# A change to a kernel

A Trainium2 kernel in Tile. Each change is traced through the code before it is run; then its result is given, and at the end why.

## The reference

~~~python
import jax, jax.numpy as jnp
from jax import lax
import numpy as np
D_MODEL = 1024
BATCH = 1
SEQ = 512
DEPTH = 1
GRID_W = 64
EPS = 1e-6
NEG_INF = -1e30
NA_HEADS = 8
NA_HEAD_DIM = 64
NA_WIN_H = 8
NA_WIN_W = 16
NA_QBLOCK_W = 16
NA_BAND_W = NA_QBLOCK_W + NA_WIN_W
NA_WIDTH = NA_HEADS * NA_HEAD_DIM
MLA_HEADS = 8
MLA_QK_NOPE = 64
MLA_QK_ROPE = 32
MLA_V_DIM = 64
MLA_Q_LORA = 256
MLA_KV_LORA = 128
MLA_QBLOCK = 128
MLA_WIDTH = MLA_HEADS * MLA_V_DIM
ROPE_THETA = 10000.0
MIX_WIDTH = NA_WIDTH + MLA_WIDTH
D_IN = 3 * NA_WIDTH + MLA_Q_LORA + MLA_KV_LORA + MLA_QK_ROPE
D_FF = 2816
kernel_name = "hybrid_na_mla_macaron_block"
def rms_norm(x, g):
    xf = x.astype(jnp.float32)
    y = xf * lax.rsqrt(jnp.mean(xf * xf, axis=-1, keepdims=True) + EPS)
    return (y * g.astype(jnp.float32)).astype(x.dtype)
def swiglu(h, w_gu, w_down):
    gate, up = jnp.split(h @ w_gu, 2, axis=-1)
    return (jax.nn.silu(gate) * up) @ w_down
def grid_rope_tables(seq):
    t = jnp.arange(seq)
    row = (t // GRID_W).astype(jnp.float32)
    col = (t % GRID_W).astype(jnp.float32)
    n_freq = MLA_QK_ROPE // 4
    inv_freq = 1.0 / (ROPE_THETA ** (jnp.arange(n_freq, dtype=jnp.float32) / n_freq))
    ang = jnp.concatenate([row[:, None] * inv_freq[None, :], col[:, None] * inv_freq[None, :]], axis=-1)
    return jnp.cos(ang), jnp.sin(ang)
def apply_rope(x, cos, sin):
    xf = x.astype(jnp.float32)
    x1, x2 = jnp.split(xf, 2, axis=-1)
    return jnp.concatenate([x1 * cos - x2 * sin, x2 * cos + x1 * sin], axis=-1).astype(x.dtype)
def neighbourhood_attention(q, k, v, rpb):
    B, S, H, D = q.shape
    R = S // GRID_W
    KH = min(NA_WIN_H, R)
    NCB = GRID_W // NA_QBLOCK_W
    rows = jnp.arange(R)
    row_start = jnp.clip(rows - KH // 2, 0, R - KH)
    key_rows = row_start[:, None] + jnp.arange(KH)
    c0 = jnp.arange(NCB) * NA_QBLOCK_W
    band_start = jnp.clip(c0 - NA_WIN_W // 2, 0, GRID_W - NA_BAND_W)
    key_cols = band_start[:, None] + jnp.arange(NA_BAND_W)
    q_cols = c0[:, None] + jnp.arange(NA_QBLOCK_W)
    win_start = jnp.clip(q_cols - NA_WIN_W // 2, 0, GRID_W - NA_WIN_W)
    kc = key_cols[:, None, :]
    col_mask = (kc >= win_start[..., None]) & (kc < win_start[..., None] + NA_WIN_W)
    row_off = key_rows - rows[:, None] + (NA_WIN_H - 1)
    col_off = jnp.clip(kc - q_cols[:, :, None] + (NA_WIN_W - 1), 0, 2 * NA_WIN_W - 2)
    bias = rpb.astype(jnp.float32)[:, row_off[:, None, None, :, None], col_off[None, :, :, None, :]]
    bias = bias.transpose(1, 2, 0, 3, 4, 5)
    bias = jnp.where(col_mask[:, None, :, None, :], bias, NEG_INF)
    qg = q.reshape(B, R, NCB, NA_QBLOCK_W, H, D)
    ridx = key_rows[:, None, :, None]
    cidx = key_cols[None, :, None, :]
    kg = k.reshape(B, R, GRID_W, H, D)[:, ridx, cidx]
    vg = v.reshape(B, R, GRID_W, H, D)[:, ridx, cidx]
    s = jnp.einsum('brnqhd,brnijhd->brnhqij', qg, kg).astype(jnp.float32) * (D ** -0.5)
    s = s + bias[None]
    sh = s.shape
    p = jax.nn.softmax(s.reshape(sh[:-2] + (sh[-2] * sh[-1],)), axis=-1).reshape(sh)
    o = jnp.einsum('brnhqij,brnijhd->brnqhd', p.astype(v.dtype), vg)
    return o.reshape(B, S, H * D)
def latent_attention(c_q, c_kv, k_rope, q_norm_g, w_uq, kv_norm_g, w_ukv, cos, sin):
    B, S, _ = c_q.shape
    H = MLA_HEADS
    q = (rms_norm(c_q, q_norm_g) @ w_uq).reshape(B, S, H, MLA_QK_NOPE + MLA_QK_ROPE)
    q_nope, q_rot = jnp.split(q, [MLA_QK_NOPE], axis=-1)
    kv = (rms_norm(c_kv, kv_norm_g) @ w_ukv).reshape(B, S, H, MLA_QK_NOPE + MLA_V_DIM)
    k_nope, v = jnp.split(kv, [MLA_QK_NOPE], axis=-1)
    q_rot = apply_rope(q_rot, cos[:, None, :], sin[:, None, :])
    k_rot = apply_rope(k_rope, cos, sin)
    scale = (MLA_QK_NOPE + MLA_QK_ROPE) ** -0.5
    nqb = S // MLA_QBLOCK
    def block(args):
        qn, qr = args
        s = (jnp.einsum('bqhd,bkhd->bhqk', qn, k_nope)
             + jnp.einsum('bqhd,bkd->bhqk', qr, k_rot)).astype(jnp.float32) * scale
        p = jax.nn.softmax(s, axis=-1)
        return jnp.einsum('bhqk,bkhd->bqhd', p.astype(v.dtype), v)
    qn_b = q_nope.reshape(B, nqb, MLA_QBLOCK, H, MLA_QK_NOPE).swapaxes(0, 1)
    qr_b = q_rot.reshape(B, nqb, MLA_QBLOCK, H, MLA_QK_ROPE).swapaxes(0, 1)
    o = lax.map(block, (qn_b, qr_b))
    return o.swapaxes(0, 1).reshape(B, S, H * MLA_V_DIM)
def setup_inputs(seed: int = 0) -> dict:
    key = jax.random.key(seed)
    ks = iter(jax.random.split(key, 32))
    def w(shape, fan_in):
        return jax.random.normal(next(ks), shape, jnp.float32) * (fan_in ** -0.5)
    def gain(n):
        return 1.0 + 0.05 * jax.random.normal(next(ks), (DEPTH, n), jnp.float32)
    L = DEPTH
    return {
        "x": jax.random.normal(next(ks), (BATCH, SEQ, D_MODEL), jnp.float32),
        "ffn1_pre_g": gain(D_MODEL),
        "ffn1_w_gu": w((L, D_MODEL, 2 * D_FF), D_MODEL),
        "ffn1_w_down": w((L, D_FF, D_MODEL), D_FF),
        "ffn1_post_g": gain(D_MODEL),
        "mix_pre_g": gain(D_MODEL),
        "w_in": w((L, D_MODEL, D_IN), D_MODEL),
        "na_rpb": 0.1 * jax.random.normal(next(ks), (L, NA_HEADS, 2 * NA_WIN_H - 1, 2 * NA_WIN_W - 1), jnp.float32),
        "mla_q_norm_g": gain(MLA_Q_LORA),
        "mla_w_uq": w((L, MLA_Q_LORA, MLA_HEADS * (MLA_QK_NOPE + MLA_QK_ROPE)), MLA_Q_LORA),
        "mla_kv_norm_g": gain(MLA_KV_LORA),
        "mla_w_ukv": w((L, MLA_KV_LORA, MLA_HEADS * (MLA_QK_NOPE + MLA_V_DIM)), MLA_KV_LORA),
        "na_out_norm_g": gain(NA_WIDTH),
        "mla_out_norm_g": gain(MLA_WIDTH),
        "w_out": w((L, MIX_WIDTH, D_MODEL), MIX_WIDTH),
        "mix_post_g": gain(D_MODEL),
        "ffn2_pre_g": gain(D_MODEL),
        "ffn2_w_gu": w((L, D_MODEL, 2 * D_FF), D_MODEL),
        "ffn2_w_down": w((L, D_FF, D_MODEL), D_FF),
        "ffn2_post_g": gain(D_MODEL),
    }
def reference(x, ffn1_pre_g, ffn1_w_gu, ffn1_w_down, ffn1_post_g, mix_pre_g, w_in, na_rpb,
              mla_q_norm_g, mla_w_uq, mla_kv_norm_g, mla_w_ukv, na_out_norm_g, mla_out_norm_g,
              w_out, mix_post_g, ffn2_pre_g, ffn2_w_gu, ffn2_w_down, ffn2_post_g):
    B, S, _ = x.shape
    cos, sin = grid_rope_tables(S)
    split_at = [NA_WIDTH, 2 * NA_WIDTH, 3 * NA_WIDTH,
                3 * NA_WIDTH + MLA_Q_LORA, 3 * NA_WIDTH + MLA_Q_LORA + MLA_KV_LORA]
    h = x
    for l in range(DEPTH):
        f = swiglu(rms_norm(h, ffn1_pre_g[l]), ffn1_w_gu[l], ffn1_w_down[l])
        h = h + 0.5 * rms_norm(f, ffn1_post_g[l])
        z = rms_norm(h, mix_pre_g[l]) @ w_in[l]
        q_na, k_na, v_na, c_q, c_kv, k_rope = jnp.split(z, split_at, axis=-1)
        hs = (B, S, NA_HEADS, NA_HEAD_DIM)
        o_na = neighbourhood_attention(q_na.reshape(hs), k_na.reshape(hs), v_na.reshape(hs), na_rpb[l])
        o_mla = latent_attention(c_q, c_kv, k_rope, mla_q_norm_g[l], mla_w_uq[l],
                                 mla_kv_norm_g[l], mla_w_ukv[l], cos, sin)
        mixed = jnp.concatenate([rms_norm(o_na, na_out_norm_g[l]),
                                 rms_norm(o_mla, mla_out_norm_g[l])], axis=-1) @ w_out[l]
        h = h + rms_norm(mixed, mix_post_g[l])
        f = swiglu(rms_norm(h, ffn2_pre_g[l]), ffn2_w_gu[l], ffn2_w_down[l])
        h = h + 0.5 * rms_norm(f, ffn2_post_g[l])
    return h
_drawn_inputs = setup_inputs
def setup_inputs(seed=0):
    import zlib
    import numpy as np
    out = dict(_drawn_inputs(seed))
    spreads = {}
    factors = {'ffn2_post_g': 3.595}
    for name, (base, spread) in spreads.items():
        noise = np.random.default_rng([zlib.crc32(name.encode()), seed]).standard_normal(out[name].shape)
        drawn = base * np.exp(spread * noise) if base else spread * noise
        out[name] = __import__('jax').numpy.asarray(drawn.astype(out[name].dtype))
    for name, factor in factors.items():
        out[name] = (out[name] * factor).astype(out[name].dtype)
    return out
~~~

## The kernel

This version passes the check below. Parts that the changes do not touch are left out, as marked.

~~~python
import math
from bisect import bisect_left, bisect_right
from contextlib import ExitStack
from heapq import heapify, heappop, heappush
import numpy as np
import concourse.bass as bass
import concourse.tile as tile
from concourse import mybir
from concourse._compat import with_exitstack
F32 = mybir.dt.float32
F32R = mybir.dt.float32r
AF = mybir.ActivationFunctionType
ALU = mybir.AluOpType
AX = mybir.AxisListType
P = 128
D = 1024
S = 512
NT = S // P
KD = D // P
FF = 2816
NFC = FF // P
GW = 64
GR = 8
EPS = 1e-6
NH = 8
TAIL = 4
class Ring:
    def __init__(self, items):
        self.items = items
        self.i = 0
    def get(self):
        r = self.items[self.i % len(self.items)]
        self.i += 1
        return r
class Plan:
    ahead, margin = 250, 0
    TAIL = {"ACT": 95, "DVE": 75, "POOL": 45, "PE": 176}
    LAG = {"ACT": 60, "DVE": 50, "POOL": 85, "PE": 120, "SP": 60}
    def __init__(self, tc):
        self.tc, self.ops, self.maps = tc, [], {}
        nc = tc.nc
        self.engines = {"ACT": nc.scalar, "DVE": nc.vector, "POOL": nc.gpsimd, "PE": nc.tensor, "SP": nc.sync}
    def engine(self, name):
        plan = self
        class Engine:
            def __getattr__(self, op):
                return lambda *a, **k: plan.add(name, op, a, k)
        return Engine()
    @staticmethod
    def runs(x):
        name, ap = x.tensor.name, [list(d) for d in x.ap]
        kind = name.rsplit("_", 1)[0]
        if kind in ("h1", "h2", "gd0", "gd1"):
            n = math.prod(c for _, c in ap)
            return [((kind, 0), [(x.offset, x.offset + n)])]
        if kind not in ("m32", "memr", "psum"):
            return []
        pitch, parts = ap[0]
        p0, o = divmod(x.offset, pitch)
        runs = [(o, o + 1)]
        for step, c in sorted(ap[1:], key=lambda d: abs(d[0])):
# ... lines 62 to 67 left out
            else:
                runs = sorted((a + step * i, b + step * i) for i in range(c) for a, b in runs)
        if kind == "psum":
            return [((kind, 0), sorted({(a // 512 * 512, (b + 511) // 512 * 512) for a, b in runs}))]
        halves = [i for i in range(2) if p0 < 64 * i + 64 and p0 + parts > 64 * i]
        return [((kind, i), runs) for i in halves]
    def touch(self, n, key, lo, hi, write, deps):
# ... lines 75 to 80 left out
        for i in range(bisect_left(starts, lo), bisect_left(starts, hi)):
            w, readers = pieces[i]
            if w is not None and w != n:
                deps.add(w)
            if write:
                deps.update(r for r in readers if r != n)
                pieces[i] = (n, ())
            elif not readers or readers[-1] != n:
                pieces[i] = (w, readers + (n,))
    def add(self, eng, op, a, k):
        is_ap = lambda x: hasattr(x, "ap") and hasattr(x, "offset")
        outs = [x for x in (*a[:1], k.get("out"), k.get("accum_out")) if x is not None and is_ap(x)]
        ins = [x for x in (*a[1:], *(v for n, v in k.items() if n not in ("out", "accum_out"))) if is_ap(x)]
        n, deps = len(self.ops), set()
        for x in ins:
            for key, runs in self.runs(x):
                for lo, hi in runs:
                    self.touch(n, key, lo, hi, key[0] == "psum", deps)
        for x in outs:
            for key, runs in self.runs(x):
                for lo, hi in runs:
                    self.touch(n, key, lo, hi, True, deps)
        cols = max(math.prod(c for _, c in list(x.ap)[1:]) for x in outs[:1] + ins)
        kind = lambda x: x.tensor.name.rsplit("_", 1)[0]
        size = math.prod(c for _, c in list(outs[0].ap))
        big = [x for x in ins if math.prod(c for _, c in list(x.ap)[1:]) > 1]
        in_sb = sum(kind(x) != "psum" for x in big)
        tail, lock, dma = self.TAIL.get(eng, 0), False, 0
        if op == "dma_start":
            run = min(list(x.ap)[-1][1] for x in (outs[0], ins[0]))
            dma = 4 * size / (300 if run >= 1024 else 280 if run >= 512 else 230 if run >= 256 else 180 if run >= 128 else 60)
            busy, tail = (330 if eng == "SP" else 400 if eng == "ACT" else 1000), 0
        elif eng == "PE":
            busy = max(109, (cols + 32) / 2.4) * (1 + (op == "matmul" and a[1].dtype == F32))
            tail += cols / 2.4 - busy
        else:
            fix, per = {"ACT": (190, 0.834) if in_sb else (132, 0.872), "DVE": (140, 1.045), "POOL": (90, 1.0)}[eng]
            if ALU.pow in a:
                fix, per = 390, 160
            elif eng == "POOL" and in_sb > 1:
                fix, per = (130, 2.2) if cols > 256 else (300, 1.2)
            fix += 90 * (AF.Exp in a) + 1280 * (cols == 1 and (AF.Exp in a or AF.Silu in a)) + 45 * (op == "scalar_tensor_tensor")
            if k.get("accum_out") is not None:
                fix += 195 if eng == "ACT" else 75
            busy = fix + per * cols - tail
            in_psum = sum(kind(x) == "psum" for x in big + outs)
            lock = in_sb > 1 or in_sb and (eng == "POOL" or not in_psum and eng == "DVE")
        self.ops.append((eng, op, a, k, deps, busy, tail, lock, dma))
    def place(self, prio, back):
        ops, n = self.ops, len(self.ops)
        left, after = self.left[back][:], self.after[back]
# ... lines 132 to 141 left out
        while done < n:
# ... lines 143 to 146 left out
            p, i = ready[e][0]
            if e != "PE" and e != "SP" and soon[e]:
                c = min(((q, s, j) for s, q, j in soon[e] if s < t + max(min(ops[i][5], self.ahead), 0 if e != "POOL" else ops[i][5]/2)), default=(p, 0, i))
                if c[0] < p - self.margin:
                    p, i = c[0], c[2]
# ... lines 152 to 157 left out
            if lk:
                s = max(s, lock)
                lock = s + busy
            if e == "PE" and not back:
                if s > idle + 1900:
                    warm = s + 3400
# ... lines 164 to 168 left out
            if xfer:
# ... lines 170 to 174 left out
                else:
# ... lines 176 to 178 left out
                    if e != "SP":
                        end = min(end, x + 2 * xfer + 500)
                    if e != "POOL":
                        landed = landed[1:] + [end]
                        free["SP"] = max(free["SP"], landed[0], dma - 4000)
# ... lines 184 to 202 left out
        self.after = f, b
# ... lines 204 to 215 left out
def r_(ap):
    return ap.bitcast(F32R)
@with_exitstack
def hybrid_block(ctx, tc, A, out):
    nc = tc.nc
    plan = Plan(tc)
    ACT, DVE, POOL, PE, SP = (plan.engine(e) for e in ("ACT", "DVE", "POOL", "PE", "SP"))
    NCOL, N32 = 53184, 14144
    sb = ctx.enter_context(tc.tile_pool(name="sb", bufs=1))
    pp = ctx.enter_context(tc.tile_pool(name="pp", bufs=1, space=bass.MemoryType.PSUM))
    dp = ctx.enter_context(tc.tile_pool(name="dp", bufs=1, space=bass.MemoryType.DRAM))
    m32 = sb.tile([P, N32], F32, name="m32")
    mem = sb.tile([P, NCOL - N32], F32R, name="memr").bitcast(F32)
    at = [0, 0]
    psum = pp.tile([P, 8 * 512], F32, name="psum")
    h1 = dp.tile([S, D], F32, name="h1")
    h2 = dp.tile([S, D], F32, name="h2")
    gd = [dp.tile([NFC * P, S], F32, name=f"gd{i}") for i in range(2)]
    def bank(i, n=512):
        return psum[:, i * 512 : i * 512 + n]
    def new(n):
        at[0] += n
        assert at[0] <= N32
        return m32[:, at[0] - n : at[0]]
    def newr(n):
        at[1] += n
        assert at[1] <= NCOL - N32
        return mem[:, at[1] - n : at[1]]
    ident = new(P)
    tokt = new(NT * 64).rearrange("p (n c) -> p n c", n=NT)
    gout = new(8)
    ones = new(2)
    ors = [new(8) for _ in range(2)]
    nhalf = new(1)
    zero = new(1)
    stat = Ring([new(8) for _ in range(24)])
    raws = Ring([new(1024) for _ in range(3)])
    his = Ring([newr(1024) for _ in range(4)])
# ... lines 254 to 256 left out
    def cut(n, k, o=0):
        return Ring([scr[:, o + i * n : o + (i + 1) * n] for i in range(k)])
# ... lines 259 to 261 left out
    gbs = Ring([gbuf[:, :1024], gbuf[:, 1024:]])
    hall = new(4096)
    h = [hall[:, n * 1024 : (n + 1) * 1024] for n in range(NT)]
    tbl = h[3][:, 512:]
    mask = h[2][:, 512:768]
    tts = [new(1024)]
    R0 = at[1]
    def reg(o, n):
        assert R0 + o + n <= NCOL - N32
        return mem[:, R0 + o : R0 + o + n]
    xb = [0, 4096]
    def xt(k, t0, t1):
        out = []
        for a in range(2):
            o = a * 2048 + k * 256
            if t1 <= 256 or t0 >= 256:
                out.append(reg(xb[t0 // 256] + o + t0 % 256, t1 - t0))
            else:
                v = reg(xb[0] + o, 256)
                out.append(bass.AP(tensor=v.tensor, offset=v.offset, ap=[v.ap[0], [xb[1] - xb[0], 2], [1, 256]]))
        return out
    DVE.memset(nhalf, -0.5)
    DVE.memset(ones, 1.0)
    DVE.memset(zero, 0.0)
    def load_g(name, n=1024):
        t = gbs.get()
        v = A[name]
        SP.dma_start(t[:, :n], bass.AP(tensor=v.tensor, offset=v.offset, ap=[[0, P], [1, n]]))
        return t
    def split(dst_hi, dst_lo, src, eng=DVE):
        ACT.copy(r_(dst_hi), src)
        eng.tensor_tensor(r_(dst_lo), src, dst_hi, ALU.subtract)
    def fetch(src, n=1024):
        raw = raws.get()[:, :n]
        SP.dma_start(raw, src)
        return raw
    def load_w(src, n=1024, eng=DVE, raw=None, to=None):
        raw = fetch(src, n) if raw is None else raw
        hi, lo = to or (his.get()[:, :n], los.get()[:, :n])
        split(hi, lo, raw, eng)
        return hi, lo
    def mm(ps, a, b, start, stop):
        return PE.matmul(ps, r_(a), r_(b), start=start, stop=stop, skip_group_check=True)
    def mm3(ps, a, b, start, stop):
        mm(ps, a[0], b[0], start, False)
        mm(ps, a[0], b[1], False, False)
        mm(ps, a[1], b[0], False, stop)
    def rstd(ms, st=stat):
        r = st.get()[:, 0:1]
        POOL.tensor_tensor(r, ms, nhalf, ALU.pow)
        return r
    def row_rms(src, scratch, scale, eps, st=stat):
        s = st.get()
        ACT.activation(scratch, src, AF.Square, scale=scale, accum_out=s[:, 0:1])
        DVE.tensor_scalar(s[:, 1:2], s[:, 0:1], eps, None, ALU.add)
        return rstd(s[:, 1:2], st)
    def norm(n, g, t=None, sq=None, st=stat):
        t = tmps.get() if t is None else t
        r = row_rms(h[n], t if sq is None else sq, 1.0 / 32, EPS, st)
        DVE.scalar_tensor_tensor(t, h[n], r, g, ALU.mult, ALU.mult)
        return t
    def put_xT(n, t, banks, raw=None):
        for hf in range(2):
            b = bank(banks[hf])
            for k in range(4):
                kk = hf * 4 + k
                PE.transpose(b[:, k * P : (k + 1) * P], t[:, kk * P : (kk + 1) * P], ident)
            bv = b.rearrange("p (k t) -> p k t", k=4)
            d = [
# ... lines 331 to 338 left out
    def ffn(w_gu, w_dn, gpost, on_tile, L, first, resid, mid_tile=None, rs=None):
# ... lines 340 to 342 left out
        def load_gu(c):
            for u in range(2):
                i = 2 * c + u
                hi, lo = load_w(w_gu[i], **L["own"].get(i, {}))
                ws[c, u] = (hi.rearrange("p (k j) -> p k j", k=KD), lo.rearrange("p (k j) -> p k j", k=KD))
        def gate_up(cs, spans, nxt):
            pb = {(c, u): bank((4 + 2 * c + u) % 8) for c in cs for u in range(2)}
            for i, (t0, t1) in enumerate(spans):
                for c in cs:
                    order = [(k, u) for u in range(2) for k in range(KD)]
                    for k, u in sorted(order) if c in by_k else order:
                        wh, wl = ws[c, u]
                        mm3(pb[c, u][:, t0:t1], (wh[:, k, :], wl[:, k, :]), xt(k, t0, t1),
                            k == 0 and i == 0, k == KD - 1 and i == len(spans) - 1)
            nxt()
            for c in cs:
# ... lines 359 to 362 left out
                else:
                    DVE.tensor_tensor(sil, pb[c, 0], rs, ALU.mult)
                    ACT.activation(sil, sil, AF.Silu)
                    DVE.tensor_tensor(sil, sil, rs, ALU.mult)
                DVE.tensor_tensor(g, pb[c, 1], sil, ALU.mult)
                SP.dma_start(gdr[c], g)
        sums, sets = L["sums"], L["sets"]
# ... lines 370 to 372 left out
        A_ = {}
        def operands(c):
# ... lines 375 to 385 left out
            lo = lambda i, j: m[:, 3584 + 512 * i : 3584 + 512 * j]
            eng = DVE if c < direct + 2 else POOL
            eng.tensor_tensor(S1, a21, a22, ALU.add)
            split(hi(0, 2), lo(0, 2), rg)
            eng.tensor_tensor(S2, S1, a11, ALU.subtract)
# ... lines 391 to 397 left out
        def winograd(c):
            b0 = (4 * c) % 8
            al, be, ga, de = (bank(b0 + i) for i in range(4))
            l, r = slice(0, 256), slice(256, 512)
            B = L["B"]
            def prod(ps, i, b):
                ah, al_ = A_[c][i]
                bh, bl = (v.rearrange("p (k t) -> p k t", k=4) for v in B[b])
                for k in range(4):
                    ks = slice(k * P, k * P + P)
                    mm3(ps, (ah[:, ks], al_[:, ks]), (bh[:, k, :], bl[:, k, :]), k == 0, k == 3)
# ... lines 409 to 418 left out
            G, U = gates.get(), ups.get()
# ... lines 420 to 422 left out
            ACT.copy(p1, al[:, l])
            DVE.tensor_tensor(pair(G[:, l], u2), two(be), twice(p1), ALU.add)
            DVE.tensor_tensor(two(u34), two(ga), twice(u2), ALU.add)
            ACT.activation(G[:, l], G[:, l], AF.Silu)
            DVE.tensor_tensor(ga[:, r], ga[:, r], u34[:, l], ALU.add)
            DVE.tensor_tensor(de, de, u34, ALU.add)
            ACT.activation(G[:, r], de[:, r], AF.Silu)
            swap = lambda x: bass.AP(tensor=x.tensor, offset=x.offset + 256, ap=[x.ap[0], [-256, 2], [1, 256]])
            up = psum[:, (b0 + 2) * 512 + 256 : (b0 + 3) * 512 + 256]
            DVE.tensor_tensor(swap(U), two(up), swap(G), ALU.mult)
            SP.dma_start(gdr[c], U)
        def after(c):
            if 0 < c < direct - 1:
                load_gu(c + 1)
            for f in steps.get(c, ()):
                f()
            if c == direct - 1:
                operands(direct)
# ... lines 441 to 459 left out
        def load_gT(c):
            raw = half_g.get()
            SP.dma_start(raw, gdr[c])
            m = slots[c]
            gT[c] = (m[:, :512], m[:, 512:])
            split(m[:, :512], m[:, 512:], raw)
        half_g = Ring([gbuf[:, 1024:1536], gbuf[:, 1536:], tts[0][:, :512], tts[0][:, 512:]])
        def down(c, n, w, first, last, hfs=(0, 1)):
            t = slice(n * P, (n + 1) * P)
            for (a, b) in ((0, 0), (0, 1), (1, 0)):
                for hf in hfs:
                    mm(bank(2 * n + hf), gT[c][a][:, t], w[b][:, hf * 512 : hf * 512 + 512],
                       first and a + b == 0, last and a == 1)
        g = load_g(gpost)
# ... lines 474 to 493 left out
        for n in range(NT):
            s = stat.get()
            t = ts.get()
            for hf in range(2):
# ... lines 498 to 500 left out
                if hf == 0 and mid_tile:
                    mid_tile(n)
                f = bank(2 * n + hf)
                ACT.activation(sqs.get(), f, AF.Square, scale=1.0 / 16, accum_out=s[:, hf : hf + 1])
                if hf:
                    DVE.tensor_scalar(s[:, 2:3], s[:, 0:1], s[:, 1:2], 4 * EPS, ALU.add, ALU.add)
                DVE.tensor_tensor(t[:, c], f, g[:, c], ALU.mult)
            r = rstd(s[:, 2:3])
            for hf in range(2):
                c = slice(hf * 512, hf * 512 + 512)
                DVE.scalar_tensor_tensor(h[n][:, c], t[:, c], r, h[n][:, c], ALU.mult, ALU.add)
            on_tile(n, t)
    def wino_steps(x, B, like):
        at = {"11": (0, 0), "21": (1, 0), "22": (1, 1), "T1": (0, 0), "T2": (1, 1), "T3": (0, 1), "T4": (1, 0)}
        def put(name):
            return lambda: split(like(B[name][0]), like(B[name][1]), x(*at[name]))
        def less(eng, a, b, out):
            return lambda: eng.tensor_tensor(x(*out), x(*a), x(*b), ALU.subtract)
        sums = {
            "T1": less(DVE, (0, 1), (0, 0), (0, 0)), "T3": less(DVE, (1, 1), (0, 1), (0, 1)),
            "T2": less(DVE, (1, 1), (0, 0), (1, 1)), "T4": less(DVE, (1, 0), (1, 1), (1, 0)),
        }
        return put, sums
    def tok_rows(v, n):
        return bass.AP(tensor=v.tensor, offset=v.offset + n * 16 * D, ap=[[D, 16], [GW * D, GR], [1, D]])
    def load_bias(i):
        v = A["rpb"]
        for c in range(16):
            src = bass.AP(tensor=v.tensor, offset=v.offset + i * 15 * 256 + 8 + c, ap=[[256, GR], [64, 32], [1, 32]])
            SP.dma_start(tts[i][GR * c : GR * c + GR, :], src)
    xall = big[:, 1024:5120].rearrange("p (k t) -> p k t", k=KD)
    xraw = [xall[:, k, :] for k in range(KD)]
    rs, one, gcol = gbuf[:, :512], tts[0][:, :P], tts[0][:, P : P + KD]
    wraw = [raws.get() for _ in range(3)] + [gbuf[:, :1024]]
    DVE.memset(one, 1.0)
    for _ in range(11):
        PE.matmul(bank(3, P), one, one, start=True, stop=True, skip_group_check=True)
    ws1 = {}
    for c in range(2):
        for u in range(2):
            ws1[c, u] = [x.get().rearrange("p (k j) -> p k j", k=KD) for x in (his, los)]
    def two(c, x, k0, k1):
        v, w = x[2 * c], x[2 * c + 1]
        return bass.AP(tensor=v.tensor, offset=v.offset + k0 * P,
                       ap=[v.ap[0], [w.offset - v.offset, 2], [1, (k1 - k0) * P]])
    def load_wx(c, k0, k1, eng=SP):
        eng.dma_start(two(c, wraw, k0, k1), A["ffn1_w_gu"][2 * c : 2 * c + 2].rearrange("u p c -> p u c")[:, :, k0 * P : k1 * P])
    def split_wx(c, k0, k1, eng=ACT):
        hi, lo, src = (two(c, x, k0, k1) for x in (his.items, los.items, wraw))
        if eng is ACT:
            ACT.copy(r_(hi), src)
        else:
            DVE.tensor_copy(r_(hi), src)
        DVE.tensor_tensor(r_(lo), src, hi, ALU.subtract)
    def load_xT(k0, k1):
        SP.dma_start(xall[:, k0:k1, :], A["xT"][k0:k1].rearrange("k p t -> p k t"))
    def split_xT(k):
        hi, lo = (
            bass.AP(tensor=v.tensor, offset=v.offset, ap=[v.ap[0], [xb[1] - xb[0], 2], [1, 256]])
            for v in (reg(xb[0] + a * 2048 + k * 256, 256) for a in range(2))
        )
        src = xraw[k].rearrange("p (a t) -> p a t", a=2)
        ACT.activation(r_(hi), src, AF.Copy, scale=gcol[:, k : k + 1])
        DVE.scalar_tensor_tensor(r_(lo), src, gcol[:, k : k + 1], hi, ALU.mult, ALU.subtract)
    ACT.dma_start(gcol, A["ffn1_pre_g"])
    load_wx(0, 0, 1)
    load_xT(0, 1)
    ACT.activation(stat.get()[:, 0:1], zero, AF.Silu)
    load_wx(1, 0, 2)
    load_wx(0, 1, 2)
    load_xT(1, 2)
    load_wx(0, 2, 4)
    load_xT(2, 4)
    load_wx(1, 2, 4)
    load_wx(0, 4, KD)
    load_xT(4, 6)
    load_wx(1, 4, KD)
    load_xT(6, 8)
    split_wx(0, 0, 1, DVE)
    split_xT(0)
    split_wx(1, 0, 2)
    split_wx(0, 1, 2)
    split_xT(1)
    for k in (2, 4, 6):
        for c in range(2):
            if k < 6:
                split_wx(c, k, 4 if k < 4 else KD)
        split_xT(k)
        split_xT(k + 1)
    SP.dma_start(ident, A["ident"])
    for n in range(NT):
        SP.dma_start(h[n], tok_rows(A["x"], n))
    for n in range(NT):
        r = row_rms(h[n], psum[:, :1024], 1.0 / 32, EPS)
        dg = gbuf[:, 512 + n * P : 512 + (n + 1) * P]
        DVE.tensor_scalar_mul(dg, ident, r)
        PE.matmul(bank(3)[:, n * P : (n + 1) * P], one, dg, start=n == 0, stop=n == NT - 1, skip_group_check=True)
    ACT.copy(rs, bank(3))
    gm, mixt = [], {}
    wv = []
    def load_wv():
        gm.append(load_g("mix_pre_g"))
        for u in range(4):
            o = 18432 + 2048 * u
            wv.append(load_w(A["w_v"][u], to=(reg(o, 1024), reg(o + 1024, 1024))))
    def mix_xT(n):
        put_xT(n, mixt[n], (2 * n, 2 * n + 1))
    def mid1(n):
        if n == 0:
            load_wv()
            load_bias(0)
        if n > 1:
            mix_xT(n - 2)
    def after1(n, t):
        mixt[n] = t
        SP.dma_start(h1[n * P : (n + 1) * P, :], h[n])
        mixt[n] = norm(n, gm[0], mixt[n], psum[:, 2 * n * 512 : (2 * n + 2) * 512])
    def pairs(spots):
        return {k: (reg(a, 1024), reg(b, 1024)) for k, (a, b) in spots.items()}
    his_los = mem[:, :7168]
    B1 = pairs({k: (8192 + 2048 * i, 9216 + 2048 * i) for i, k in enumerate(("11", "21", "22", "T1", "T2", "T3", "T4"))})
    def scale(k):
        return lambda: DVE.scalar_tensor_tensor(xraw[k], xraw[k], gcol[:, k : k + 1], rs, ALU.mult, ALU.mult)
    put, sums = wino_steps(lambda i, j: xall[:, 4 * i : 4 * i + 4, 256 * j : 256 * j + 256], B1,
                           lambda v: v.rearrange("p (k t) -> p k t", k=4))
    steps1 = {
        2: [scale(k) for k in range(8)] + [put("11")],
        3: [sums["T1"], put("21"), put("22"), sums["T3"]],
        4: [sums["T2"], put("T1"), put("T3"), sums["T4"]], 5: [put("T2"), put("T4")],
    }
    L1 = {
        "tmp": Ring([h[0], h[1]]), "sums": (hall[:, :2048], hall[:, 2048:]),
        "sets": (reg(22528, 7168), reg(0, 7168), his_los), "B": B1, "steps": steps1, "direct": 6,
        "own": {4 + u: {"to": (reg(22528 + 2048 * u, 1024), reg(23552 + 2048 * u, 1024))} for u in range(2)},
        "order": lambda c: 1 if c < 8 else (c + 1) % 2,
        "slots": [1024 * i for i in range(7)] + [8192 + 1024 * i for i in range(6)]
        + [26624 + 1024 * i for i in range(4)] + [7168] + [14336 + 1024 * i for i in range(4)],
        "last_w": (26624, 27648),
    }
    ffn(A["ffn1_w_gu"], A["ffn1_w_down"], "ffn1_post_g", after1, L1, ws1, lambda n: tok_rows(A["x"], n), mid1, rs)
    scb, trb, pob, prb = Ring((0, 1)), Ring((2, 3)), Ring((4, 5)), Ring((6, 7))
    def nb():
        return prb.get()
    V = reg(8192, 4096).rearrange("p (n c) -> p n c", n=NT)
    def put_v(V, n, ps):
        v = V[:, n, :]
        f = lambda o, s: bass.AP(tensor=v.tensor, offset=v.offset + o, ap=[v.ap[0], [256, 4], [s, 2], [1, 64]])
        split(f(0, 192), f(64, 64), ps.rearrange("p (j e d) -> p j e d", j=4, e=2))
    half = cut(256, 6)
    tts.append(scr[:, 1536:2560])
    for n in range(NT):
        ps = bank(2 * n)
        for k in range(KD):
            w = [a.rearrange("p (k c) -> p k c", k=2)[:, k % 2, :] for a in wv[k // 2]]
            mm3(ps, xt(k, n * P, (n + 1) * P), w, k == 0, k == KD - 1)
        put_v(V, n, ps)
        if n < 2:
            mix_xT(n + 2)
    SP.dma_start(mask, A["mask"])
    SP.dma_start(gout, A["g_o"])
    qk = {}
    def qk_pair(j):
        m = reg(15360 + 3200 * (j % 2), 3200)
        t4 = [m[:, 1152 + i * 512 : 1664 + i * 512] for i in range(4)]
        qk[j] = [(m[:, 0:576], t4[0], t4[1]), (m[:, 576:1152], t4[2], t4[3])]
        for u in range(2):
            wh, wl = (a.rearrange("p (k c) -> p k c", k=KD) for a in load_w(A["w_qk"][2 * j + u]))
            ps = bank(nb())
            for k in range(KD):
                mm3(ps, (wh[:, k, :], wl[:, k, :]), xt(k, 0, S), k == 0, k == KD - 1)
            for e in range(2):
                q, kh, kl = qk[j][e]
                src = ps[e * 64 : e * 64 + 64, :]
                a, b = e * 64, 64 - e * 64
                if u == 0:
                    ACT.activation(r_(q[a : a + 64, :S]), src, AF.Copy, scale=-0.125)
                    DVE.scalar_tensor_tensor(r_(q[b : b + 64, :S]), src, -0.125, q[a : a + 64, :S], ALU.mult, ALU.subtract)
                    DVE.tensor_copy(r_(q[:, S:]), q[:, 0:64])
                else:
                    ACT.copy(r_(kh[a : a + 64]), src)
                    DVE.tensor_tensor(r_(kl[a : a + 64]), src, kh[a : a + 64], ALU.subtract)
                    ACT.copy(r_(kh[b : b + 64]), src)
                    POOL.tensor_copy(r_(kl[b : b + 64]), kl[a : a + 64])
    oT = {}
    oA = reg(26624, 4096)
    Q_AT = (7168, 5120, 18432, 19456, 20480, 12288, 13312, 25600)
    W_AT = ((4096, 4608, 6144, 6656), (7168, 7680, 21504, 22016), (18432, 18944, 22528, 23040), (23552, 24064, 15872, 17920))
    sqs = [h[0][:, 512:], tts[0][:, :512]]
    def put_o(j, ps, c0=0):
# ... lines 690 to 693 left out
        ACT.activation(r_(hi), ps, AF.Copy, scale=gout[:, j : j + 1])
        DVE.scalar_tensor_tensor(r_(lo), ps, gout[:, j : j + 1], hi, ALU.mult, ALU.subtract)
        acc = sqs[g][:, c0 : c0 + w]
        def square(o):
            if g:
                POOL.tensor_tensor(o, ps, ps, ALU.mult)
            else:
                ACT.activation(o, ps, AF.Square)
        if j % 4 == 0:
            square(acc)
# ... lines 704 to 706 left out
        if j % 4 < 3:
            POOL.tensor_tensor(acc, acc, sq, ALU.add)
    def o_rstd(g, ns):
        b = bank(trb.get(), 8)
        w = 2 * len(ns)
        for i, v in enumerate((sqs[g], sqr)):
            for n, t in enumerate(ns):
                PE.matmul(b[:, 2 * n : 2 * n + 2], v[:, t * P : (t + 1) * P], ones, start=i + n == 0,
                          stop=i == 1, skip_group_check=True)
        s = stat.get()[:, :w]
        DVE.tensor_scalar(s, b[:, :w], 1.0 / 512, EPS, ALU.mult, ALU.add)
        r = ors[g][:, 2 * ns[0] : 2 * ns[0] + w]
        POOL.tensor_tensor(r, s, nhalf.to_broadcast([P, w]), ALU.pow)
        return ors[g][:, ::2]
    def by_column(l, k, o, outs):
        DVE.reciprocal(l[:, :k], l[:, :k])
        v = bass.AP(tensor=l.tensor, offset=l.offset, ap=[l.ap[0], [1, k], [0, 64]])
        POOL.tensor_copy(o.rearrange("p (k c) -> p k c", k=k), v)
        for n, out in enumerate(outs):
            PE.transpose(out, o[:, n * P : (n + 1) * P], ident)
    def na_bias(hd):
        tt = tts[hd // 4].rearrange("p (r j c) -> p r j c", r=GR, j=4)[:, :, hd % 4, :]
        tm = tmr.get()
        rev = tt[:, ::-1, ::-1].rearrange("p r c -> p c r")
        f = lambda x: x.rearrange("p (c r) -> p c r", r=GR)
        z = zero.to_broadcast([P, 16, GR])
        POOL.tensor_tensor(f(tm[:, :256]), f(mask), rev, ALU.subtract)
        for p, o in ((slice(0, 64), 0), (slice(64, P), 16)):
            POOL.tensor_tensor(f(tm[p, 256:]), z[p], rev[p, o : o + 16, :], ALU.subtract)
        return tm
    tmr = Ring([gbuf[:, 384 * i : 384 * i + 384] for i in range(3)])
    tms = {}
    def na_pair(j):
        po = [bank(pob.get()) for _ in range(2)]
        heads = qk[j]
        l = stat.get()
        ov = h[1][:, 512:]
        for e in range(2):
# ... lines 745 to 752 left out
            for n in range(NT):
                qn = q[:, 64 + n * P : 64 + (n + 1) * P]
                ps = bank(scb.get(), 256)
                s = stat.get()
                mn = s[:, 0:1]
                if n < 3:
# ... lines 759 to 761 left out
                    DVE.tensor_tensor_reduce(out=sc, in0=ps, in1=tm[:, :256], scale=1.0, scalar=3.0e38,
                                             op0=ALU.add, op1=ALU.min, accum_out=mn)
                else:
                    for i, k in enumerate((kh, kl)):
# ... lines 766 to 768 left out
                    for p, o in ((slice(0, 64), P), (slice(64, P), 0)):
                        DVE.tensor_tensor_reduce(out=sc[p], in0=ps[p, o : o + P], in1=tm[p, 256:], scale=1.0,
                                                 scalar=3.0e38, op0=ALU.add, op1=ALU.min, accum_out=mn[p])
                ACT.activation(sc, sc, AF.Exp, bias=mn, scale=-1.0, accum_out=l[:, 2 * n + e : 2 * n + e + 1])
                L = sc.shape[-1]
                bt = bank(trb.get(), L)
                for i in range(L // P):
                    PE.transpose(bt[:, i * P : (i + 1) * P], sc[:, i * P : (i + 1) * P], ident)
                c = 64 + 256 * n
                if n < 3:
# ... lines 779 to 782 left out
            if e:
                o, r = gbuf[:, 1152:1664], bank(trb.get())
                v = r[:, 448:]
                v = bass.AP(tensor=v.tensor, offset=v.offset, ap=[v.ap[0], [-448, 2], [1, 64]])
# ... lines 787 to 795 left out
            ACT.copy(ov[a : a + 64], po[e][b : b + 64])
            DVE.tensor_tensor(ov[a : a + 64], po[e][a : a + 64], ov[a : a + 64], ALU.add)
        DVE.tensor_tensor(o, ov, o, ALU.mult)
        put_o(j, o)
    pts = Ring([reg(21760, 1792), reg(23552, 1792)])
# ... lines 801 to 817 left out
        SP.dma_start(t, bass.AP(tensor=v.tensor, offset=v.offset + o, ap=[[0, P], [1, t.shape[-1]]]))
    cb = [t[:, :512] for t in h]
    wc = [load_w(A["w_c"][u], 832) for u in range(4)]
    for n in range(NT):
        ps = bank(nb(), 416)
        for k in range(KD):
            w = [a.rearrange("p (k c) -> p k c", k=2)[:, k % 2, :] for a in wc[k // 2]]
            mm3(ps, xt(k, n * P, (n + 1) * P), w, k == 0, k == KD - 1)
        s = stat.get()
        ACT.activation(cb[n][:, :256], ps[:, :256], AF.Square, scale=1.0 / 16, accum_out=s[:, 0:1])
        ACT.activation(cb[n][:, 256:384], ps[:, 256:384], AF.Square, accum_out=s[:, 1:2])
        DVE.tensor_scalar(s[:, 2:3], s[:, 0:1], EPS, None, ALU.add)
        DVE.tensor_scalar(s[:, 3:4], s[:, 1:2], 1.0 / 128, EPS, ALU.mult, ALU.add)
        r = stat.get()
        POOL.tensor_tensor(r[:, 0:2], s[:, 2:4], nhalf.to_broadcast([P, 2]), ALU.pow)
        r1, r2 = r[:, 0:1], r[:, 1:2]
        c = cb[n]
        DVE.scalar_tensor_tensor(c[:, 0:256], ps[:, 0:256], r1, gc[0], ALU.mult, ALU.mult)
        DVE.scalar_tensor_tensor(c[:, 256:384], ps[:, 256:384], r2, gc[1], ALU.mult, ALU.mult)
        tk = tokt[:, n, :]
        DVE.tensor_tensor(c[:, 384:416], ps[:, 384:416], tk[:, 0:32], ALU.mult)
        v = ps[:, 400:416]
        v = bass.AP(tensor=v.tensor, offset=v.offset, ap=[v.ap[0], [-16, 2], [1, 16]])
        DVE.tensor_tensor(c[:, 416:448].rearrange("p (a c) -> p a c", a=2), v,
                          tk[:, 32:64].rearrange("p (a c) -> p a c", a=2), ALU.mult)
        v = [bass.AP(tensor=x.tensor, offset=x.offset, ap=[x.ap[0], [0, 2], [1, 32]])
             for x in (c[:, 384:416], c[:, 416:448])]
        DVE.tensor_tensor(c[:, 448:512].rearrange("p (a c) -> p a c", a=2), v[0], v[1], ALU.add)
    prep = Ring(list(range(6)))
    cT = reg(14336, 4096).rearrange("p (a b t) -> p a b t", a=2, b=4)
    cTh = [cT[:, 0, i, :] for i in range(4)]
    cTl = [cT[:, 1, i, :] for i in range(4)]
    for n in range(NT):
        b = bank(nb())
        for i in range(4):
            PE.transpose(b[:, i * P : (i + 1) * P], cb[n][:, i * P : (i + 1) * P], ident)
        t = slice(n * P, (n + 1) * P)
        split(cT[:, 0, :, t], cT[:, 1, :, t], b.rearrange("p (b t) -> p b t", b=4))
# ... lines 856 to 862 left out
    for n in range(NT):
        ps = bank(prep.get())
        t = slice(n * P, (n + 1) * P)
        mm3(ps, (cTh[2][:, t], cTl[2][:, t]), wv, True, True)
        put_v(V2, n, ps)
    Q = {}
    wq = {}
    def q_weights(u):
        raw = raws.get()
        to, src = raw.rearrange("p (i c) -> p i c", i=8), A["w_uq"][u].rearrange("p (i c) -> p i c", i=8)
        for o, c0, c1 in ((0, 0, 96), (96, 80, 96), (112, 64, 80)):
            SP.dma_start(to[:, :, o : o + c1 - c0], src[:, :, c0:c1])
        wq[u] = [x.rearrange("p (k h c) -> p k h c", k=2, h=4) for x in load_w(None, raw=raw)]
    def q_head(hd):
        hi, lo = wq[hd // 4]
        i = hd % 4
        ps = bank(prep.get())
        for k in range(2):
            mm3(ps, (hi[:, k, i, :], lo[:, k, i, :]), (cTh[k], cTl[k]), k == 0, k == 1)
        q = reg(Q_AT[hd], 1024)
        Q[hd] = (q[:, :512], q[:, 512:])
        DVE.tensor_tensor(ps, ps, tbl, ALU.mult)
        split(q[:, :512], q[:, 512:], ps)
    q_weights(0)
# ... lines 887 to 894 left out
    def rope_rows(hd):
        k = cT[64:128, :, 3, :]
        d = kbuf[hd][0][64:128, :]
        step = kbuf[hd][1].offset - kbuf[hd][0].offset
        o = r_(bass.AP(tensor=d.tensor, offset=d.offset, ap=[d.ap[0], [step, 2], [1, 512]]))
        POOL.dma_start(o, r_(k))
    def k_pair(j):
        ps = bank(prep.get())
        w = [a[:, j * P : (j + 1) * P] for a in wk]
        mm3(ps, w, (cTh[2], cTl[2]), True, True)
        for e in range(2):
            hd = 2 * j + e
            kh, kl = kbuf[hd]
            split(kh[0:64], kl[0:64], ps[e * 64 : e * 64 + 64, :])
    def mla_pair(j, hf):
        po = bank(pob.get())
        c0 = hf * 256
        o = osr.get()
        l = stat.get()
        for e in range(2):
            hd = 2 * j + e
# ... lines 916 to 919 left out
            for n in (2 * hf, 2 * hf + 1):
                t = slice(n * P, (n + 1) * P)
                ps = bank(scb.get())
                mm3(ps, (qh[:, t], ql[:, t]), kt, True, True)
                s = stat.get()
                DVE.tensor_reduce(s[:, 0:1], ps, AX.X, ALU.min)
                sc = half.get()
                i = 2 * (n % 2) + e
                ACT.activation(sc, ps, AF.Exp, bias=s[:, 0:1], scale=-1.0, accum_out=l[:, i : i + 1])
                bt = bank(trb.get())
                for m in range(NT):
                    PE.transpose(bt[:, m * P : (m + 1) * P], sc[:, m * P : (m + 1) * P], ident)
                t = slice(n % 2 * P, (n % 2 + 1) * P)
                split(ph[:, :, t], pl[:, :, t], bt.rearrange("p (m t) -> p m t", m=NT))
# ... lines 934 to 939 left out
            ACT.copy(o[a : a + 64], pe[b : b + 64])
            DVE.tensor_tensor(o[a : a + 64], pe[a : a + 64], o[a : a + 64], ALU.add)
        r = rowb.get()
        by_column(l, 4, tts[0][:, 512:768], [r[:, :P], r[:, P:]])
        DVE.tensor_tensor(o, r, o, ALU.mult)
        put_o(4 + j, o, c0)
    scb, trb, pob, prb = Ring((0, 1)), Ring((2, 3)), Ring((4,)), Ring((5, 6))
    rowb = Ring([bank(7)[:, :256], bank(7)[:, 256:]])
    pts = Ring([reg(8192, 2048), reg(10240, 2048)])
    half, osr = cut(512, 4), cut(256, 2, 2048)
    def w_out_a(n, hf):
        t, c = slice(n * P, (n + 1) * P), slice(hf * 512, hf * 512 + 512)
        ps = bank(nb())
        for j in range(4):
            oh, ol = oT[j]
            mm3(ps, (oh[:, t], ol[:, t]), (wa[j][0][:, c], wa[j][1][:, c]), j == 0, j == 3)
        ACT.activation(h[n][:, c], ps, AF.Copy, scale=rA[:, n : n + 1])
    def w_b(j):
        to = [reg(o, 512) for o in W_AT[j]]
        step = [b - a for a, b in zip(W_AT[j][::2], W_AT[j][1::2])]
        raw = fetch(A["w_out"][4 + j]).rearrange("p (a c) -> p a c", a=2)
        hi, lo = (bass.AP(tensor=x.tensor, offset=x.offset, ap=[x.ap[0], [d, 2], [1, 512]])
                  for x, d in zip(to[::2], step))
        split(hi, lo, raw, POOL)
        return to[:2], to[2:]
    def w_out_b(n, b0, hr):
        t = slice(n * P, (n + 1) * P)
        mx = h[n]
        SP.dma_start(hr, h1[n * P : (n + 1) * P, :])
        ps = psum[:, b0 * 512 : b0 * 512 + 1024]
        for j in range(4):
            oh, ol = oT[4 + j]
            for hf in range(2):
                c = slice(hf * 512, hf * 512 + 512)
                mm3(ps[:, c], (oh[:, t], ol[:, t]), (wb[j][0][hf], wb[j][1][hf]), j == 0, j == 3)
        DVE.scalar_tensor_tensor(mx, ps, rB[:, n : n + 1], mx, ALU.mult, ALU.add)
        sq = reg(14336, 1)
        sq = r_(bass.AP(tensor=sq.tensor, offset=sq.offset, ap=[sq.ap[0], [2048, 2], [1, 512]]))
        r = row_rms(mx.rearrange("p (a c) -> p a c", a=2), sq, 1.0 / 32, EPS, bst)
        DVE.tensor_tensor(mx, mx, gp, ALU.mult)
        DVE.scalar_tensor_tensor(mx, mx, r, hr, ALU.mult, ALU.add)
        SP.dma_start(h2[n * P : (n + 1) * P, :], mx)
        r = row_rms(mx.rearrange("p (a c) -> p a c", a=2), sq, 1.0 / 32, EPS, bst)
        DVE.scalar_tensor_tensor(hr, mx, r, gn, ALU.mult, ALU.mult)
        put_xT(n, hr, (2, 3), mx)
    for hd in range(1, NH - 1):
# ... lines 986 to 988 left out
    rope_rows(NH - 1)
    wa = [load_w(A["w_out"][j], eng=POOL) for j in range(4)]
    gp, gn = load_g("mix_post_g"), load_g("ffn2_pre_g")
    wb = [w_b(0)]
# ... lines 993 to 1011 left out
    def after2(n, t):
        for hf in range(2):
            c = slice(hf * 512, hf * 512 + 512)
            SP.dma_start(tok_rows(out, n)[:, :, c], h[n][:, c])
    B2 = pairs({"11": (xb[0], xb[0] + 2048), "21": (xb[0] + 1024, xb[0] + 3072), "22": (xb[1] + 1024, xb[1] + 3072)}
               | {k: (4096 + 2048 * i, 5120 + 2048 * i) for i, k in enumerate(("T1", "T2", "T3", "T4"))})
    h4 = hall.rearrange("p (n k t) -> p n k t", n=NT, k=KD)
    put, sums = wino_steps(lambda i, j: h4[:, 2 * j : 2 * j + 2, 4 * i : 4 * i + 4, :], B2,
                           lambda v: v.rearrange("p (k n t) -> p n k t", k=4, n=2))
    steps2 = {1: [sums["T1"], sums["T3"], sums["T2"], put("T1"), sums["T4"]], 2: [put("T2"), put("T3"), put("T4")]}
    L2 = {
        "tmp": cut(1024, 3), "sums": (hall[:, :2048], gbuf),
        "sets": (reg(12288, 7168), reg(19456, 7168), his_los), "B": B2, "steps": steps2, "direct": 3,
        "own": {4: {"to": (reg(20480, 1024), reg(24576, 1024)), "eng": POOL}},
        "order": lambda c: c % 2,
        "slots": [19456 + 1024 * i for i in range(7)] + [4096 + 1024 * i for i in range(15)],
# ... lines 1028 to 1031 left out
def _tables():
# ... lines 1033 to 1049 left out
    f = lambda a: np.ascontiguousarray(a, dtype=np.float32)
    return {"ident": f(np.eye(P)), "tbl": f(tbl), "tokt": f(tok.reshape(P, NT * 64)), "mask": f(m)}
def _layout(inputs):
    a = {k: np.asarray(v) for k, v in inputs.items()}
    x = a["x"].reshape(GR, GW, KD, P)
    d = {"x": a["x"].reshape(S, D), "xT": x.transpose(2, 3, 1, 0).reshape(KD, P, S)}
    for n in ("ffn1", "ffn2"):
        w = a[n + "_w_gu"].reshape(KD, P, 2, NFC, P)
        d[n + "_w_gu"] = w.transpose(3, 2, 1, 0, 4).reshape(2 * NFC, P, 1024)
        d[n + "_w_down"] = a[n + "_w_down"].reshape(FF, D)
    for n in ("ffn1_pre_g", "ffn1_post_g", "mix_pre_g", "mix_post_g", "ffn2_pre_g", "ffn2_post_g"):
        d[n] = a[n].reshape(1, D)
    d["ffn1_pre_g"] = a["ffn1_pre_g"].reshape(KD, P).T
    w = a["w_in"].reshape(KD, P, 1952)
    qk = w[:, :, :1024].reshape(KD, P, 2, 4, P)
    d["w_qk"] = qk.transpose(3, 2, 1, 0, 4).reshape(8, P, 1024)
    d["w_v"] = w[:, :, 1024:1536].reshape(4, 2, P, 512).transpose(0, 2, 1, 3).reshape(4, P, 1024)
# ... lines 1067 to 1077 left out
def kernel(**inputs):
# ... lines 1079 to 1082 left out
    for name, a in _layout(inputs).items():
        arrays["in_" + name] = a
        aps[name] = nc.dram_tensor("in_" + name, a.shape, mybir.dt.from_np(a.dtype), kind="ExternalInput").ap()
    out = nc.dram_tensor("out_0", (S, D), F32, kind="ExternalOutput").ap()
    with tile.TileContext(nc, schedule_with_timeline_sim=True) as tc:
        hybrid_block(tc, aps, out)
    r = run_bass_kernel_spmd(nc, [arrays], core_ids=[0])
    return np.asarray(r.results[0]["out_0"]).reshape(1, S, D)
~~~

## The check

Each version is built for the chip and then run in the instruction-level simulator with its race detector on. The run must end, and the outputs must be finite and agree with the reference within bounds. A version can fail by a data race, a semaphore race, a deadlock, NaN or inf, wrong values, a read of memory that it has not written, or a refusal by the build. The simulator fills memory that was never written with NaN and refuses most reads of bytes that still belong to an earlier tile. Tile gives a tile its slot at its first write; tiles of one tag take their slots in the order in which the code first writes them, while other ready work may be reordered; a deadlock over slots is found when the kernel is built.

## Change 1, to the kernel above

~~~diff
--- before.py
+++ after.py
@@ -588,12 +588,21 @@
         split_xT(k)
         split_xT(k + 1)
     SP.dma_start(ident, A["ident"])
+    for k in range(KD):
+        i = 1024 + 512 * ((k - 1) % 3 + 1 if k else 0)
+        o = hall[:, 1024 + i : 1536 + i]
+        ACT.activation(o, xraw[k], AF.Square)
+        if k:
+            POOL.tensor_tensor(h[2][:, :512], h[2][:, :512], o, ALU.add)
     for n in range(NT):
-        SP.dma_start(h[n], tok_rows(A["x"], n))
+        PE.matmul(bank(3)[:, 2 * n : 2 * n + 2], h[2][:, n * P : (n + 1) * P], ones, start=n == 0, stop=True,
+                  skip_group_check=True)
+    s = stat.get()
+    DVE.tensor_scalar(s[:, 0:4], bank(3)[:, 0:8:2], 1.0 / D, EPS, ALU.mult, ALU.add)
+    POOL.tensor_tensor(s[:, 4:8], s[:, 0:4], nhalf.to_broadcast([P, 4]), ALU.pow)
     for n in range(NT):
-        r = row_rms(h[n], psum[:, :1024], 1.0 / 32, EPS)
         dg = gbuf[:, 512 + n * P : 512 + (n + 1) * P]
-        DVE.tensor_scalar_mul(dg, ident, r)
+        DVE.tensor_scalar_mul(dg, ident, s[:, 4 + n : 5 + n])
         PE.matmul(bank(3)[:, n * P : (n + 1) * P], one, dg, start=n == 0, stop=n == NT - 1, skip_group_check=True)
     ACT.copy(rs, bank(3))
     gm, mixt = [], {}
~~~

### Trace

1. The diff, hunk by hunk.
 - New loop over k: `ACT.activation(o, xraw[k], AF.Square)` into `hall`, then a POOL add into `h[2][:, :512]`.
 - The four `SP.dma_start(h[n], tok_rows(A["x"], n))` loads are removed. Four `PE.matmul` calls into `bank(3)[:, 2n:2n+2]` replace them, with rhs `ones`.
 - One `stat` slot `s`: a DVE affine from bank 3 into `s[:, 0:4]`, then a POOL pow into `s[:, 4:8]`.
 - `row_rms(h[n], psum[:, :1024], ...)` is removed, and `dg` is scaled by `s[:, 4 + n : 5 + n]`. The later `one`/`dg` matmuls and the copy to `rs` are unchanged.

2. Indices into `hall`. The conditional sits inside the parentheses, so `i = 1024 + 512 * (0)` at k=0 gives `hall[:, 2048:2560]`, which is `h[2][:, :512]`. At k=1, (0 % 3)+1 = 1 gives i = 1536 and columns 2560:3072. At k=2 the columns are 3072:3584, and at k=3 they are 3584:4096. At k=4, (3 % 3)+1 = 1 returns to 2560:3072, and k=7 does the same. The top is 4096, the exact width of `hall`. No slot after k=0 touches 2048:2560, so the accumulator is seeded by k=0 and only added to afterwards.

3. Is a scratch slot overwritten at k=4 while POOL still reads it for k=1? Both accesses name the tile `m32`, and `touch` records the POOL reader and makes the ACT write depend on it. Tile also derives its semaphores from accesses to the same tile. ACT at k=4 therefore waits for POOL at k=1. The seven in-place adds form a chain through `h[2][:, :512]`, each depending on the last. Each Pool core reads no partition that another Pool core wrote, since both inputs and the output share partitions 0 to 127.

4. Is `xraw[k]` still raw x here? The only writer after the load is `scale(k)`, listed in `steps1` at key 2, which runs inside `ffn` later in program order. `split_xT` only reads it. So the squares are of x without the gain, as `row_rms(h[n])` was. The definition of `big` is left out, but `hall` comes from its own `new(4096)` call, and `new` only advances `at[0]`, so `hall` is a fresh range of `m32`.

5. Token order. `_layout` builds `xT` as `x.transpose(2, 3, 1, 0)` of (GR, GW, KD, P), so column t = w*8 + r. `tok_rows(v, n)` starts at token 16n with 16 steps of D, then 8 of GW*D: its partition p = c*8 + r with w = 16n + c. Column 128n + p of `xT` is thus the token on partition p of the old `h[n]`. The stationary operand `h[2][:, n*128:(n+1)*128]` therefore puts token 128n + p on output partition p. The contraction is over the 128 features of each k-slice, and the eight slices were already added, giving all 1024 features.

6. The matmul operands. `h[2]` is in `m32`, float32, and `ones` is `new(2)` with `DVE.memset(ones, 1.0)`, distinct from `one`. Both operands are fp32 on 128 partitions, with output [128, 2] in one bank, the same shape as in `o_rstd`. `h[2][:, :512]` is written in full by k=0 before any read.

7. Do the matmuls with `start=False` for n=1, 2, 3 add onto old data? The eleven warm-up matmuls left bits set in columns 0 to 127 of bank 3. The n=0 matmul has `start=True`, and the Trainium skill's PSUM page says the first matmul's flag clears the bits of the whole 2 KiB bank in the quadrants written, here all four. Columns 2:4, 4:6 and 6:8 then have clear bits, so those writes overwrite. `stop=True` has no effect on the bits, and `skip_group_check=True` is passed. The order of n=0 first is kept: `runs` rounds PSUM to the bank and every bank-3 access counts as a write, so each depends on the previous one.

8. The read of bank 3. `bank(3)[:, 0:8:2]` names columns 0, 2, 4, 6, all written, one per n. DVE reads fp32 PSUM, one tensor input, with immediates `1.0 / D` and `EPS`. D is the module constant 1024 and no local of that name is printed, so mean + EPS equals the former Square with scale 1/32 plus EPS.

9. Can `dg` matmul n=0, which also starts in bank 3, hit the bank while DVE reads it? It needs `dg`, which needs `s[:, 4:5]`, which needs the POOL pow, which needs the DVE result: a true data chain. For n=1 to 3, bits outside columns 0:128 were cleared by that new start, so they overwrite too. `rs` still receives r broadcast by the all-ones `one`.

10. The POOL pow has `s[:, 0:4]` and `nhalf.to_broadcast([P, 4])`, both in SBUF, so GpSimd never touches PSUM; `nhalf` is memset to -0.5. Slots are 8 wide, so 4:8 fits. `s` is one of 24 ring items, and taking fewer items shifts the rotation uniformly; reuse is tracked as for any `m32` access.

11. Removed loads: does anything later need x in `h`? `L1["sums"]` is `(hall[:, :2048], hall[:, 2048:])`, and `operands` writes S1 to S4, so the old contents could not have survived to the residual. The call passes `lambda n: tok_rows(A["x"], n)` as `resid`; the lines that use it are left out, yet the old loads were already overwritten by S1 to S4 and `tmp`. In `gate_up` the printed branch writes `sil` by `DVE.tensor_tensor(sil, pb[c, 0], rs, ...)` before reading it, so an unwritten `h[0]` or `h[1]` is not read there. The WAR of the S1 write against the new matmuls' reads of `h[2]` is tracked on `m32`.

12. The removed `row_rms` scratch was banks 0 and 1; nothing read it. No tile, tag or space grows, and no hand-written wait goes with the removed lines.

13. Weighing. No fault followed from the steps. The riskiest new access is the set of `start=False` matmuls into bank 3 over warm-up bits; it is closed by `start=n == 0` together with the bank-wide ordering in `runs`. What remains is the unseen part of `ffn` and of the planner. The forecast is that the version passes.

Verdict before the run: it passes the check (chance of passing: 93 in 100).

### Result

The version passed the check.

## Why change 1 passed

A near version gave wrong values:

~~~text
output 0 (1, 512, 1024): relative error 4.620e-02 (under 2e-2 is asked for); farthest at (0, 408, 558): 4.320675849914551 for 3.703144073486328
~~~

From that version to this one:

~~~diff
--- before.py
+++ after.py
@@ -590,5 +590,6 @@
     SP.dma_start(ident, A["ident"])
     for k in range(KD):
-        o = h[2 + k % 2][:, k // 2 % 2 * 512 : k // 2 % 2 * 512 + 512]
+        i = 1024 + 512 * ((k - 1) % 3 + 1 if k else 0)
+        o = hall[:, 1024 + i : 1536 + i]
         ACT.activation(o, xraw[k], AF.Square)
         if k:
~~~

The change keeps a running sum of squares in `h[2][:, :512]`, columns 2048:2560 of `hall`, and recycles scratch beside it. The place most likely to break is a later square landing on the accumulator.

`i = 1024 + 512 * ((k - 1) % 3 + 1 if k else 0)` prevents that. k=0 alone lands at 2048. k=1..7 land at 2560, 3072, 3584, 2560, 3072, 3584, 2560.

The near version used `h[2 + k % 2][:, k // 2 % 2 * 512 : ...]`. At k=4 that is `h[2][:, :512]` again. The Square overwrites the sum of slices 0 to 3, and the POOL add then adds the block to itself. The accumulator ends as twice slice 4 plus slices 5, 6 and 7: five slice-weights where eight are due.

`rs` is then too large, by about sqrt(1.6) for slices of like energy (an estimate, not run). It stays finite, matching relative error 4.620e-02 with no NaN. Dependency tracking orders these accesses but cannot see that the sum was still wanted. The rule comes from the code's own index arithmetic. The near version's message gives only the error; its trace to k=4 is read from the differing line.

On a chip. No chip run of this version is shown, and a pass in the simulator leaves that open.

The trace in hindsight. One statement is false: step 4 calls `scale(k)` the only writer of `xraw[k]` after the load, but the `sums` entries of `steps1` (keys 3 and 4) also write `xall`, through `x(*out)` in `less`. They too run inside `ffn`, later in program order, so the conclusion of step 4 holds. Step 2 decided it: recounted, the scratch starts are 2560, 3072 and 3584, ending at 4096, and only k=0 touches 2048:2560, which is exactly where the near version differs. Step 13 ranked the `start=False` matmuls as riskiest, while the known fault sat in the index that step 2 had closed. Step 11 rests on left-out lines of `operands` and of the residual load for the claim that nothing later needs x in `hall`. The pass settles that doubt in the simulator. It likewise settles the unseen parts of `runs` and `touch` relied on in steps 3 and 7, there only.

To carry over. When a loop accumulates into one block and cycles scratch through neighbouring blocks, list every trip's column range and check that none after the seed falls on the accumulator; dependency tracking will order such an overwrite, not prevent it.
